# Rearranging PSUM banks for group norm, attention values and the output projection, with later convolution taps and direct waits on the AdaLN matmul count

A Trainium2 kernel in raw Bass, reviewed for correctness before it was run.

## The reference

~~~python
import math
import jax, jax.numpy as jnp
from jax import lax
import numpy as np
D_MODEL = 1024
BATCH = 1
SEQ = 256
DEPTH = 1
MIX_WIDTH = D_MODEL
HEAD_DIM = 64
ATTN_WIDTH = MIX_WIDTH // 2
N_ATTN_HEADS = ATTN_WIDTH // HEAD_DIM
CONV_WIDTH = MIX_WIDTH - ATTN_WIDTH
CONV_GROUPS = 8
CONV_KERNEL = 31
MOBA_BLOCK = 256
MOBA_TOPK = 3
Q_CHUNK = 32
N_BUCKETS = 32
MAX_DISTANCE = 1024
FFN_HIDDEN = 2816
FFN_CONV = 3
EPS = 1e-6
NEG = -1e30
kernel_name = "hymba_moba_conformer_convffn_adaln"
def rmsnorm(x, g):
    xf = x.astype(jnp.float32)
    y = xf * lax.rsqrt(jnp.mean(xf * xf, axis=-1, keepdims=True) + EPS)
    return y.astype(x.dtype) * g
def group_norm(x, g, b, groups):
    B, S, C = x.shape
    xf = x.astype(jnp.float32).reshape(B, S, groups, C // groups)
    mu = jnp.mean(xf, axis=-1, keepdims=True)
    var = jnp.mean(jnp.square(xf - mu), axis=-1, keepdims=True)
    y = ((xf - mu) * lax.rsqrt(var + EPS)).reshape(B, S, C)
    return y.astype(x.dtype) * g + b
def causal_dwconv(x, w, b):
    K, C = w.shape
    y = lax.conv_general_dilated(
        x, w[:, None, :], window_strides=(1,), padding=[(K - 1, 0)],
        dimension_numbers=("NWC", "WIO", "NWC"), feature_group_count=C)
    return y + b
def t5_bucket(dist):
    n = jnp.maximum(dist, 0)
    max_exact = N_BUCKETS // 2
    nf = jnp.maximum(n, 1).astype(jnp.float32)
    large = max_exact + (jnp.log(nf / max_exact) / math.log(MAX_DISTANCE / max_exact)
                         * (N_BUCKETS - max_exact)).astype(jnp.int32)
    large = jnp.minimum(large, N_BUCKETS - 1)
    return jnp.where(n < max_exact, n, large)
def moba_attention(q, k, v, rel_bias):
    B, H, S, hd = q.shape
    s_pad = -(-S // MOBA_BLOCK) * MOBA_BLOCK
    pad = ((0, 0), (0, 0), (0, s_pad - S), (0, 0))
    k_p = jnp.pad(k, pad)
    v_p = jnp.pad(v, pad)
    nb = s_pad // MOBA_BLOCK
    topk = min(MOBA_TOPK, nb)
    kb = k_p.reshape(B, H, nb, MOBA_BLOCK, hd)
    vb = v_p.reshape(B, H, nb, MOBA_BLOCK, hd)
    kmean = jnp.mean(kb, axis=3)
    scale = hd ** -0.5
    b_idx = jnp.arange(B)[:, None, None, None]
    h_idx = jnp.arange(H)[None, :, None, None]
    h_idx5 = jnp.arange(H)[None, :, None, None, None]
    offs = jnp.arange(MOBA_BLOCK)
    n_chunks = S // Q_CHUNK
    def chunk(ci):
        q0 = ci * Q_CHUNK
        ib = q0 // MOBA_BLOCK
        qc = lax.dynamic_slice_in_dim(q, q0, Q_CHUNK, axis=2)
        qpos = q0 + jnp.arange(Q_CHUNK)
        gate = jnp.einsum("bhqd,bhnd->bhqn", qc, kmean).astype(jnp.float32)
        gate = jnp.where(jnp.arange(nb) < ib, gate, -jnp.inf)
        _, idx = lax.top_k(gate, topk)
        valid = jnp.arange(topk) < ib
        k_sel = kb[b_idx, h_idx, idx]
        v_sel = vb[b_idx, h_idx, idx]
        s_sel = jnp.einsum("bhqd,bhqnkd->bhqnk", qc, k_sel).astype(jnp.float32) * scale
        kpos_sel = idx[..., None] * MOBA_BLOCK + offs
        bucket_sel = t5_bucket(qpos[None, None, :, None, None] - kpos_sel)
        s_sel = s_sel + rel_bias[h_idx5, bucket_sel].astype(jnp.float32)
        s_sel = jnp.where(valid[:, None], s_sel, NEG)
        k_own = lax.dynamic_slice_in_dim(k_p, ib * MOBA_BLOCK, MOBA_BLOCK, axis=2)
        v_own = lax.dynamic_slice_in_dim(v_p, ib * MOBA_BLOCK, MOBA_BLOCK, axis=2)
        s_own = jnp.einsum("bhqd,bhkd->bhqk", qc, k_own).astype(jnp.float32) * scale
        d_own = qpos[:, None] - (ib * MOBA_BLOCK + offs)[None, :]
        s_own = s_own + rel_bias[:, t5_bucket(d_own)][None].astype(jnp.float32)
        s_own = jnp.where(d_own >= 0, s_own, NEG)
        s_all = jnp.concatenate(
            [s_sel.reshape(B, H, Q_CHUNK, topk * MOBA_BLOCK), s_own], axis=-1)
        p = jax.nn.softmax(s_all, axis=-1).astype(v.dtype)
        p_sel = p[..., :topk * MOBA_BLOCK].reshape(B, H, Q_CHUNK, topk, MOBA_BLOCK)
        p_own = p[..., topk * MOBA_BLOCK:]
        return (jnp.einsum("bhqnk,bhqnkd->bhqd", p_sel, v_sel)
                + jnp.einsum("bhqk,bhkd->bhqd", p_own, v_own))
    out = lax.map(chunk, jnp.arange(n_chunks))
    return out.transpose(1, 0, 3, 2, 4).reshape(B, S, H, hd)
def setup_inputs(seed: int = 0) -> dict:
    key = jax.random.key(seed)
    ks = jax.random.split(key, 20)
    D, F = D_MODEL, FFN_HIDDEN
    n_in = 3 * ATTN_WIDTH + 2 * CONV_WIDTH
    nrm = jax.random.normal
    f32 = jnp.float32
    return {
        "x": nrm(ks[0], (BATCH, SEQ, D), f32),
        "c": nrm(ks[1], (BATCH, D), f32),
        "rel_bias": 0.5 * nrm(ks[2], (N_ATTN_HEADS, N_BUCKETS), f32),
        "ada_w": 0.5 * D ** -0.5 * nrm(ks[3], (DEPTH, D, 6 * D), f32),
        "ada_b": 0.02 * nrm(ks[4], (DEPTH, 6 * D), f32),
        "norm1_g": 1.0 + 0.05 * nrm(ks[5], (DEPTH, D), f32),
        "w_in": D ** -0.5 * nrm(ks[6], (DEPTH, D, n_in), f32),
        "q_norm_g": 1.0 + 0.05 * nrm(ks[7], (DEPTH, HEAD_DIM), f32),
        "k_norm_g": 1.0 + 0.05 * nrm(ks[8], (DEPTH, HEAD_DIM), f32),
        "conv_dw_w": CONV_KERNEL ** -0.5 * nrm(ks[9], (DEPTH, CONV_KERNEL, CONV_WIDTH), f32),
        "conv_dw_b": 0.02 * nrm(ks[10], (DEPTH, CONV_WIDTH), f32),
        "conv_norm_g": 1.0 + 0.05 * nrm(ks[11], (DEPTH, CONV_WIDTH), f32),
        "conv_norm_b": 0.02 * nrm(ks[12], (DEPTH, CONV_WIDTH), f32),
        "w_out": MIX_WIDTH ** -0.5 * nrm(ks[13], (DEPTH, MIX_WIDTH, D), f32),
        "norm2_g": 1.0 + 0.05 * nrm(ks[14], (DEPTH, D), f32),
        "w_up": D ** -0.5 * nrm(ks[15], (DEPTH, D, 2 * F), f32),
        "ffn_dw_w": FFN_CONV ** -0.5 * nrm(ks[16], (DEPTH, FFN_CONV, 2 * F), f32),
        "ffn_dw_b": 0.02 * nrm(ks[17], (DEPTH, 2 * F), f32),
        "w_down": F ** -0.5 * nrm(ks[18], (DEPTH, F, D), f32),
    }
def reference(x, c, rel_bias, ada_w, ada_b, norm1_g, w_in, q_norm_g, k_norm_g,
              conv_dw_w, conv_dw_b, conv_norm_g, conv_norm_b, w_out, norm2_g,
              w_up, ffn_dw_w, ffn_dw_b, w_down):
    B, S, D = x.shape
    H, hd = N_ATTN_HEADS, HEAD_DIM
    sc = jax.nn.silu(c)
    for l in range(DEPTH):
        mod = sc @ ada_w[l] + ada_b[l]
        sh1, sc1, g1, sh2, sc2, g2 = [m[:, None, :] for m in jnp.split(mod, 6, axis=-1)]
        xn = rmsnorm(x, norm1_g[l]) * (1.0 + sc1) + sh1
        proj = xn @ w_in[l]
        q, k, v, ca, cg = jnp.split(
            proj, np.cumsum([ATTN_WIDTH] * 3 + [CONV_WIDTH]).tolist(), axis=-1)
        q = rmsnorm(q.reshape(B, S, H, hd), q_norm_g[l]).transpose(0, 2, 1, 3)
        k = rmsnorm(k.reshape(B, S, H, hd), k_norm_g[l]).transpose(0, 2, 1, 3)
        v = v.reshape(B, S, H, hd).transpose(0, 2, 1, 3)
        y_attn = moba_attention(q, k, v, rel_bias).reshape(B, S, ATTN_WIDTH)
        a = ca * jax.nn.sigmoid(cg)
        a = causal_dwconv(a, conv_dw_w[l], conv_dw_b[l])
        a = jax.nn.silu(group_norm(a, conv_norm_g[l], conv_norm_b[l], CONV_GROUPS))
        y_mix = jnp.concatenate([y_attn, a], axis=-1) @ w_out[l]
        x = x + g1 * y_mix
        xn2 = rmsnorm(x, norm2_g[l]) * (1.0 + sc2) + sh2
        h = causal_dwconv(xn2 @ w_up[l], ffn_dw_w[l], ffn_dw_b[l])
        u, g = jnp.split(h, 2, axis=-1)
        x = x + g2 * ((jax.nn.silu(g) * u) @ w_down[l])
    return x
_drawn_inputs = setup_inputs
def setup_inputs(seed=0):
    import zlib
    import numpy as np
    out = dict(_drawn_inputs(seed))
    spreads = {}
    factors = {'rel_bias': 2.933,
     'ada_b': 2.775,
     'norm1_g': 6.585,
     'q_norm_g': 8.0,
     'k_norm_g': 8.0,
     'conv_dw_b': 8.0,
     'conv_norm_g': 7.189,
     'conv_norm_b': 29.733,
     'norm2_g': 3.757,
     'ffn_dw_b': 8.0}
    for name, (base, spread) in spreads.items():
        noise = np.random.default_rng([zlib.crc32(name.encode()), seed]).standard_normal(out[name].shape)
        drawn = base * np.exp(spread * noise) if base else spread * noise
        out[name] = __import__('jax').numpy.asarray(drawn.astype(out[name].dtype))
    for name, factor in factors.items():
        out[name] = (out[name] * factor).astype(out[name].dtype)
    return out
~~~

## The kernel before

This version passed the check below.

Parts that the change does not touch are left out, as marked.

~~~python
import math
from contextlib import ExitStack
import numpy as np
import concourse.bass as bass
from concourse import mybir
D_MODEL, SEQ = 1024, 256
HEADS, HEAD_DIM = 8, 64
CONV_TAPS, FFN_TAPS = 31, 3
FFN_HIDDEN = 2816
N_BUCKETS, MAX_DISTANCE = 32, 1024
EPS, NEG = 1e-6, -1e30
P = 128
KT = D_MODEL // P
ST = SEQ // P
CT = D_MODEL // 2 // P
FT = FFN_HIDDEN // P
SLOT = 2048
ADA_GROUPS = [(0, 1, 2, 3), (4, 5, 10, 11), (6, 7, 8, 9)]
UP_DOWN = [("up", 0), ("up", 1)]
for _i in range(FT // 2):
    if _i + 1 < FT // 2:
        UP_DOWN += [("up", 2 * _i + 2), ("up", 2 * _i + 3)]
    UP_DOWN += [("down", _i)]
ADA_AFTER = {("conv", 2): 1, ("conv", 3): 1, ("qk", 0): 1, ("qk", 1): 1, ("qk", 2): 1, ("qk", 3): 2}
ADA_AT_HEAD = (2, 2, 1)
SHARED_K = 3
FIRST = 2
STREAM = [("ada", 0), ("conv", 0), ("ada", 1), ("ada", 2), ("conv", 1),
# ... lines 29 to 36 left out
ADA_LATE = range(_ada, 3 * KT)
STREAM += [("ada", n) for n in ADA_LATE] + [("out", j) for j in range(4)] + UP_DOWN
OUT_TILES = [0, 1, 4, 5, 6, 7, 2, 3]
SPLIT = [x for x in STREAM if x[0] != "ada"]
POOL_LOW = range(3, 10)
AT = {x: n for n, x in enumerate(STREAM)}
SP_AT = {x: m for m, x in enumerate(SPLIT)}
RAW, PARTS = 6, 3
PIECE = SLOT // 4
POOL_FROM = 1280
COLS = {}
# ... lines 48 to 53 left out
N_COLS = _at
TAPS = [(t, i) for p in (0, 2) for i in range(CONV_TAPS) for t in (p, p + 1)]
PAIR_TAPS = (len(TAPS) // 2, len(TAPS))
CONV_BANK = (7, 3)
# ... lines 58 to 65 left out
def hymba_layer(nc, stream, x_t, x_rows, cols_in, ada_b_gates, rel_bias, out):
    f32, f32r = mybir.dt.float32, mybir.dt.float32r
    ALU, ACT = mybir.AluOpType, mybir.ActivationFunctionType
    toeplitz_rows = nc.dram_tensor("toeplitz_rows", [HEADS, 384], f32, kind="Internal").ap()
    ctx = ExitStack()
    with ctx:
        def sb(name, shape, dt=f32):
            return ctx.enter_context(nc.sbuf_tensor(name, shape, dt))
        def sem(name):
            return ctx.enter_context(nc.semaphore(name))
        bank = [ctx.enter_context(nc.psum_tensor(f"bank{i}", [P, 512], f32)) for i in range(8)]
# ... lines 77 to 139 left out
        norm1_copied, norm1_turned, norm1_read, norm1_scale = (
            sem(s) for s in ("norm1_copied", "norm1_turned", "norm1_read", "norm1_scale"))
        pool_step, ones_ready, consts_ready = sem("pool_step"), sem("ones_ready"), sem("consts_ready")
        ada_used, w_used = sem("ada_used"), sem("w_used")
        lo_rest = sem("lo_rest")
        hi_piece, lo_piece = sem("hi_piece"), sem("lo_piece")
        hi_done, lo_done = sem("hi_done"), sem("lo_done")
        silu_c_ready, xsq_left, xsq_right, ssq_ready, rms_ready = (
            sem(s) for s in ("silu_c_ready", "xsq_left", "xsq_right", "ssq_ready", "rms_ready"))
        mod_done, mod_rows_ready, mod_cols_ready = sem("mod_done"), sem("mod_rows_ready"), sem("mod_cols_ready")
        mod_cols_read = sem("mod_cols_read")
        gate_bc, gate_ready, gate2_ready = sem("gate_bc"), sem("gate_ready"), sem("gate2_ready")
        xn_full, xn_hi, xn_lo, xn_lo_pool = (sem(s) for s in ("xn_full", "xn_hi", "xn_lo", "xn_lo_pool"))
        sig_ready, glu_ready = sem("sig_ready"), sem("glu_ready")
        tap = sem("tap")
        qk_raw, qk_sq_ready, qk_ssq, qk_std, qk_inverted, qk_turned, qk_rs, qk_bc, qk_normed = (
            sem(s) for s in ("qk_raw", "qk_sq_ready", "qk_ssq", "qk_std", "qk_inverted", "qk_turned", "qk_rs", "qk_bc", "qk_normed"))
        v_ready, rinv_ready, xhat_ready, mixed = sem("v_ready"), sem("rinv_ready"), sem("xhat_ready"), sem("mixed")
        scores, biased, peaked, exped, inverted, normed, turned, turned_copied, attended, att_hi, att_lo = (
# ... lines 159 to 177 left out
        def arrived(eng, kind, i):
            n = AT[kind, i]
            eng.wait_ge(raw_ready[n % RAW], 16 * (n // RAW + 1))
        def parts(m):
            return w_hi[:, m % PARTS, :], w_lo[:, m % PARTS, :]
        def conv_sum(j):
            return bank[CONV_BANK[j // 2]][:, (j % 2) * SEQ:(j % 2) * SEQ + SEQ]
        POOL_LOWS = 5
        ROWS = [(0, P, P), (P, 384, 0)]
        GN_BANK = (6, 5)
        OUT_BANK = 4
        HIGH_AT_HEAD = {0: SP_AT["out", 0], 2: SP_AT["out", 1], 4: SP_AT["out", 2], 5: SP_AT["out", 3], 6: SP_AT["up", 0]}
        LOW_AT_HEAD = {1: SP_AT["out", 0], 4: SP_AT["out", 1], 5: SP_AT["out", 2], 6: SP_AT["out", 3], 7: SP_AT["up", 0]}
        block = ctx.enter_context(nc.Block())
        @block.sync
        def _(sp):
            sp.dma_start(xt[:, 0:KT // 2, :], x_t[:, 0:KT // 2, :]).then_inc(xt_left, 16)
            sp.dma_start(xt[:, KT // 2:, :], x_t[:, KT // 2:, :]).then_inc(xt_right, 16)
            sp.dma_start(cols[:, :], cols_in).then_inc(cols_ready, 16)
            for n, (kind, i) in enumerate(STREAM):
                if n >= RAW:
                    k0, i0 = STREAM[n - RAW]
                    if k0 == "ada":
                        sp.wait_ge(ada_used, i0 + 1)
                    else:
                        sp.wait_ge(lo_done, SP_AT[k0, i0] + 1)
                        if SP_AT[k0, i0] in POOL_LOW:
                            sp.wait_ge(lo_rest, POOL_LOW.index(SP_AT[k0, i0]) + 1)
                sp.dma_start(raw[:, n % RAW, :], stream[n]).then_inc(raw_ready[n % RAW], 16)
                if (kind, i) == ("v", 1):
# ... lines 208 to 289 left out
        def _(act):
# ... lines 291 to 332 left out
            def conv_gate(j):
                act.wait_ge(w_used, SP_AT["conv", j] + 1)
                if j >= 2:
                    act.wait_ge(glu_ready, j - 1)
                nc.scalar.activation(glu_gate[:, j % 2, :], bank[j % 2][:, 0:SEQ], ACT.Sigmoid).then_inc(sig_ready, 1)
            def qk_raw_out(j):
                act.wait_ge(w_used, SP_AT["qk", j] + 1)
                nc.scalar.activation(qk[:, j, :], bank[j % 2][:, :], ACT.Copy).then_inc(qk_raw, 1)
                if j >= 2:
                    act.wait_ge(qk_ssq, j - 1)
# ... lines 343 to 362 left out
                    nc.scalar.activation(prob[:, h % 3, a:b], prob[:, h % 3, a:b], ACT.Exp, bias=npeak[:, n:n + 1],
                                         accum_out=total[:, n:n + 1]).then_inc(exped, 1)
            def turn_copy(h):
                act.wait_ge(turned, h + 1)
                if h >= 2:
                    act.wait_ge(attended, h - 1)
                nc.scalar.activation(prob_t[:, h % 2, :], bank[2][:, 0:384], ACT.Copy).then_inc(turned_copied, 1)
            def att_hi_part(j):
                act.wait_ge(attended, 2 * j + 2)
                nc.scalar.activation(act_hi[:, j, :], bank[3][:, 0:SEQ], ACT.Copy).then_inc(att_hi, 1)
            def gn_deviation():
                act.wait_ge(gn_ssq, 1)
                nc.scalar.activation(gn_stat[:, :], bank[6][:, 0:ST * 8], ACT.Sqrt, scale=1.0 / 64,
                                     bias=eps[:, :]).then_inc(gn_std, 1)
            def gn_swish():
                for j in range(CT):
                    act.wait_ge(gn_scaled, j + 1)
                    nc.scalar.activation(xmod[:, CT + j, :], conv[:, j, :], ACT.Silu, bias=col("gn_b", j)).then_inc(gn_silu, 1)
            nc.scalar.activation(half2[:, 0:1], eps[:, :], ACT.Exp)
            act.wait_ge(w_used, SP_AT["v", 1] + 1)
            for t in range(ST):
                nc.scalar.activation(v[:, t, :], bank[4 + t][:, :], ACT.Copy).then_inc(v_ready, 1)
            exps(0)
            for h in range(HEADS):
# ... lines 387 to 400 left out
            for i in range(2 * ST):
                t = i // 2
                if i == 2 * ST - 1:
# ... lines 404 to 407 left out
                    break
                act.wait_ge(x2_right if i % 2 else x2_left, i // 2 + 1)
                nc.scalar.activation(xmod[:, 2 * i:2 * i + 2, :].rearrange("p a b -> p (a b)"),
                                     xr[:, i // 2, (i % 2) * 512:(i % 2) * 512 + 512], ACT.Square,
# ... lines 412 to 458 left out
        def _(dve):
            def split_lo(m):
# ... lines 461 to 464 left out
                if m >= PARTS:
                    dve.wait_ge(w_used, m - PARTS + 1)
                cut = slice(0, POOL_FROM if m in POOL_LOW else SLOT)
                nc.vector.tensor_tensor(w_lo[:, m % PARTS, cut], slot(*SPLIT[m])[:, cut],
                                        w_hi[:, m % PARTS, cut].bitcast(f32), ALU.subtract).then_inc(lo_done, 1)
            dve.wait_ge(xt_right, 16)
            nc.vector.tensor_tensor(xmod[:, KT // 2:, :], xt[:, KT // 2:, :], xt[:, KT // 2:, :], ALU.mult).then_inc(xsq_right, 1)
            dve.wait_ge(rms_ready, 1)
            nc.vector.reciprocal(rinv[:, :], rms[:, :]).then_inc(rinv_ready, 1)
# ... lines 474 to 490 left out
            def norm1_columns(k):
                dve.wait_ge(norm1_turned, k + 1)
                columns = bank[6 + k % 2]
                nc.vector.tensor_tensor(shift[:, 0, k:k + 1], columns[:, 2 * k:2 * k + 1], col("sh1_b", k), ALU.add)
                nc.vector.tensor_tensor(scale[:, 0, k:k + 1], columns[:, 2 * k + 1:2 * k + 2], col("sc1_b", k),
                                        ALU.add).then_inc(norm1_read, 1)
                dve.wait_ge(norm1_read, k + 1)
                nc.vector.scalar_tensor_tensor(scale[:, 0, k:k + 1], scale[:, 0, k:k + 1], 1.0, col("norm1_g", k), ALU.add,
                                               ALU.mult).then_inc(norm1_scale, 1)
                dve.wait_ge(norm1_scale, k + 1)
            def mod_rows_out():
                dve.wait_ge(mod_done, 2)
                nc.vector.tensor_copy(mod_rows[:, :], bank[7][:, :]).then_inc(mod_rows_ready, 1)
            def norm2_columns():
                dve.wait_ge(mod_cols_ready, 1)
                turned_rows = bank[4][:, :].rearrange("p (j q r) -> p q j r", j=4, q=4)
                nc.vector.tensor_tensor(shift[:, 1, :].rearrange("p (q j) -> p q j", q=2), turned_rows[:, 0:2, :, 0],
                                        cols_of("sh2_b").rearrange("p (q j) -> p q j", q=2), ALU.add)
                nc.vector.tensor_tensor(scale[:, 1, :].rearrange("p (q j) -> p q j", q=2), turned_rows[:, 2:4, :, 0],
                                        cols_of("sc2_b").rearrange("p (q j) -> p q j", q=2), ALU.add).then_inc(mod_cols_read, 1)
                dve.wait_ge(mod_cols_read, 1)
                nc.vector.scalar_tensor_tensor(scale[:, 1, :], scale[:, 1, :], 1.0, cols_of("norm2_g"), ALU.add,
                                               ALU.mult).then_inc(mod_cols_read, 1)
                dve.wait_ge(mod_cols_read, 2)
            for k in range(KT):
                nc.vector.tensor_tensor(xt[:, k, :], xt[:, k, :], rinv[:, :], ALU.mult).then_inc(xhat_ready, 1)
                norm1_columns(k)
                dve.wait_ge(xhat_ready, k + 1)
                nc.vector.tensor_scalar(xmod[:, k, :], xt[:, k, :], scale[:, 0, k:k + 1], shift[:, 0, k:k + 1],
                                        ALU.mult, ALU.add).then_inc(xn_full, 1)
                if k >= POOL_LOWS:
                    xn_low(k)
# ... lines 523 to 528 left out
            done_taps, glus = [0], [0]
            def taps(n):
                for n_tap in range(done_taps[0], min(done_taps[0] + n, len(TAPS))):
                    j, i = TAPS[n_tap]
# ... lines 533 to 539 left out
                    else:
                        dve.wait_ge(tap, TAPS.index((j, i - 1)) + 1)
                        to = conv_sum(j) if i < CONV_TAPS - 1 else conv[:, j, :]
                        nc.vector.scalar_tensor_tensor(to, glu[:, j, i:i + SEQ], w, conv_sum(j),
                                                       ALU.mult, ALU.add).then_inc(tap, 1)
                    done_taps[0] = n_tap + 1
            def after(m):
                kind, j = SPLIT[m]
                if kind == "conv":
                    dve.wait_ge(sig_ready, j + 1)
                    nc.vector.tensor_tensor(glu[:, j, CONV_TAPS - 1:], bank[4 + j if j < FIRST else j % 2][:, SEQ:2 * SEQ],
                                            glu_gate[:, j % 2, :], ALU.mult).then_inc(glu_ready, 1)
                    glus[0] += 1
            dve.wait_ge(consts_ready, 1)
            for m in range(SP_AT["v", 0] + 1):
                if m >= 1:
                    after(m - 1)
                if 1 <= m <= SP_AT["v", 1] - 2:
                    split_lo(m + 2)
                if 2 <= m:
                    taps(14)
            def gn_centre(g):
                dve.wait_ge(gn_mean, g + 1)
                dve.wait_ge(tap, PAIR_TAPS[g])
                both = conv[:, 2 * g:2 * g + 2, :].rearrange("p a b -> p (a b)")
                nc.vector.tensor_tensor(both, both, bank[GN_BANK[g]][:, :], ALU.subtract).then_inc(gn_centred, 1)
            def gn_scale():
                dve.wait_ge(gn_sq, 2)
                for j in range(CT):
                    dve.wait_ge(gn_bc, j // 2 + 1)
                    half = slice((j % 2) * SEQ, (j % 2) * SEQ + SEQ)
                    nc.vector.scalar_tensor_tensor(conv[:, j, :], conv[:, j, :], col("gn_g", j),
                                                   bank[GN_BANK[j // 2]][:, half], ALU.mult, ALU.mult).then_inc(gn_scaled, 1)
            def mix_parts():
                for j in range(CT):
                    dve.wait_ge(gn_silu, j + 1)
                    nc.vector.tensor_copy(act_hi[:, CT + j, :], xmod[:, CT + j, :]).then_inc(mix_hi, 1)
                for j in range(CT):
                    dve.wait_ge(mix_hi, j + 1)
                    nc.vector.tensor_tensor(act_lo[:, CT + j, :], xmod[:, CT + j, :], act_hi[:, CT + j, :].bitcast(f32),
                                            ALU.subtract).then_inc(mix_lo, 1)
            def qk_normalise(j):
                dve.wait_ge(qk_bc, j + 1)
                dve.wait_ge(qk_raw, j + 1)
                for part, gain in enumerate((q_gain[:, :], col("k_g"))):
                    cut = slice(part * SEQ, (part + 1) * SEQ)
                    nc.vector.scalar_tensor_tensor(qk[:, j, cut], qk[:, j, cut], gain, bank[j % 2][:, cut], ALU.mult,
                                                   ALU.mult).then_inc(qk_normed, 1)
            dve.wait_ge(qk_std, 1)
            nc.vector.reciprocal(qk_inv[:, :], qk_stat[:, :]).then_inc(qk_inverted, 1)
            taps(4)
            dve.wait_ge(qk_turned, 1)
            nc.vector.tensor_copy(qk_rstd[:, :], bank[6][0:16, SEQ:2 * SEQ]).then_inc(qk_rs, 1)
            taps(len(TAPS))
            qk_normalise(0)
            qk_normalise(1)
            dve.wait_ge(mod_done, 1)
            dve.wait_ge(gates_b_ready, 16)
            nc.vector.tensor_tensor(gates_b[:, :], bank[2][:, :], gates_b[:, :], ALU.add).then_inc(mod_rows_ready, 1)
            qk_normalise(2)
            qk_normalise(3)
            def add_bias(h):
                dve.wait_ge(scores, h + 1)
                if h >= 3:
                    dve.wait_ge(turned, h - 2)
                for t, (a, b, c) in enumerate(ROWS):
                    n = 2 * h + t
                    nc.vector.tensor_tensor_reduce(prob[:, h % 3, a:b], bank[h % 2][:, a:b], bias[:, h, SEQ - 1 - c::-1],
                                                   1.0, 2 * NEG, ALU.add, ALU.max, peak[:, n:n + 1]).then_inc(biased, 1)
                dve.wait_ge(biased, 2 * h + 2)
                nc.vector.tensor_scalar(npeak[:, 2 * h:2 * h + 2], peak[:, 2 * h:2 * h + 2], -1.0, None,
                                        ALU.mult).then_inc(peaked, 1)
            def normalise(h):
                dve.wait_ge(exped, 2 * h + 2)
                nc.vector.reciprocal(rtotal[:, 2 * h:2 * h + 2], total[:, 2 * h:2 * h + 2]).then_inc(inverted, 1)
                dve.wait_ge(inverted, h + 1)
                for t, (a, b, _) in enumerate(ROWS):
                    n = 2 * h + t
                    last = nc.vector.tensor_scalar(prob[:, h % 3, a:b], prob[:, h % 3, a:b], rtotal[:, n:n + 1], None,
                                                   ALU.mult)
                last.then_inc(normed, 1)
            def att_lo_part(j):
                dve.wait_ge(att_hi, j + 1)
                nc.vector.tensor_tensor(act_lo[:, j, :], bank[3][:, 0:SEQ], act_hi[:, j, :].bitcast(f32),
                                        ALU.subtract).then_inc(att_lo, 1)
            dve.wait_ge(bias_ready, 16)
            add_bias(0)
            add_bias(1)
            for h in range(HEADS):
                normalise(h)
                if h == 4:
                    gn_scale()
                if h == 0:
                    gn_centre(0)
                    gn_centre(1)
                elif h + 1 < HEADS:
                    add_bias(h + 1)
                if h in (1, 2):
                    dve.wait_ge(gate_bc, h)
                    nc.vector.tensor_copy(gate[:, 0, h * 512 - 512:h * 512], bank[4][:, :]).then_inc(gate_ready, 1)
                if h == 2:
                    dve.wait_ge(gn_std, 1)
                    nc.vector.reciprocal(gn_inv[:, :], gn_stat[:, :]).then_inc(gn_inverted, 1)
                    mod_rows_out()
                elif h == 3:
                    dve.wait_ge(gn_turned, 1)
                    nc.vector.tensor_copy(gn_rstd[:, :], bank[6][0:8, SEQ:2 * SEQ]).then_inc(gn_rs, 1)
# ... lines 647 to 654 left out
            dve.wait_ge(xr_ready, 16)
            def x2_diagonal(t):
                dve.wait_ge(x2_std, t + 1)
                nc.vector.reciprocal(rinv2[:, t:t + 1], rms2[:, t:t + 1]).then_inc(x2_rs, 1)
                dve.wait_ge(x2_rs, t + 1)
                nc.vector.tensor_scalar(diag[:, t, :], ident[:, :], rinv2[:, t:t + 1], None, ALU.mult).then_inc(x2_diag, 1)
            def gated_mixer(i):
                half = slice((i % 2) * 512, (i % 2) * 512 + 512)
                dve.wait_ge(mixed, i + 1)
                nc.vector.tensor_tensor(tmp[:, i, :], bank[OUT_BANK + i][:, :], gate[:, 0, half], ALU.mult).then_inc(x2_part, 1)
            for t in range(ST):
                gated_mixer(2 * t)
                gated_mixer(2 * t + 1)
                if t == 1:
                    x2_diagonal(0)
                dve.wait_ge(x2_part, 2 * t + 2)
                nc.vector.tensor_tensor(xr[:, t, 512:], xr[:, t, 512:], tmp[:, 2 * t + 1, :], ALU.add).then_inc(x2_right, 1)
            dve.wait_ge(x2_right, ST)
            nc.vector.tensor_tensor_reduce(out_rows[:, 2 * ST - 1, :], xr[:, ST - 1, 512:], xr[:, ST - 1, 512:], 1.0, 0.0,
                                           ALU.mult, ALU.add, ssq2[:, 2 * ST - 1:]).then_inc(x2_sq_last, 1)
            x2_diagonal(1)
            split_lo(SP_AT["up", 1])
            for k in range(KT):
                dve.wait_ge(xn2_full, k + 1)
                nc.vector.tensor_copy(act_hi[:, k, :], xt[:, k, :]).then_inc(xn2_hi, 1)
                if k % 2 == 1:
                    dve.wait_ge(xn2_hi, k)
                    nc.vector.tensor_tensor(act_lo[:, k - 1, :], xt[:, k - 1, :], act_hi[:, k - 1, :].bitcast(f32),
                                            ALU.subtract).then_inc(xn2_lo, 1)
            def earlier_taps(t):
                for g in range(2):
                    dve.wait_ge(tap2, 2 * t + g + 1)
                    nc.vector.scalar_tensor_tensor(ug[:, t % 2, g, 1:], bank[4 + 2 * (t % 2) + g][:, 0:SEQ - 1],
                                                   col("ffn_w", (g * FT + t) * FFN_TAPS + 1), ug[:, t % 2, g, 1:],
                                                   ALU.mult, ALU.add).then_inc(tap1, 1)
                for g in range(2):
                    dve.wait_ge(tap1, 2 * t + g + 1)
                    nc.vector.scalar_tensor_tensor(ug[:, t % 2, g, 2:], bank[4 + 2 * (t % 2) + g][:, 0:SEQ - 2],
                                                   col("ffn_w", (g * FT + t) * FFN_TAPS), ug[:, t % 2, g, 2:],
                                                   ALU.mult, ALU.add).then_inc(tap0, 1)
            def gate_hidden(t):
                dve.wait_ge(gated, t + 1)
                if t >= 2:
                    dve.wait_ge(hid_lo_ready, t - 1)
                nc.vector.tensor_tensor(hid[:, t % 2, :], ug[:, t % 2, 0, :], silu_g[:, t % 2, :],
                                        ALU.mult).then_inc(hidden, 1)
            def hid_low(t):
                dve.wait_ge(hid_hi_ready, t + 1)
                if t >= 4:
                    dve.wait_ge(w_used, SP_AT["down", t // 2 - 2] + 1)
                nc.vector.tensor_tensor(hid_lo[:, t % 4, :], hid[:, t % 2, :], hid_hi[:, t % 4, :].bitcast(f32),
                                        ALU.subtract).then_inc(hid_lo_ready, 1)
# ... lines 707 to 716 left out
            for i in range(2 * ST - 1):
                half = slice((i % 2) * 512, (i % 2) * 512 + 512)
                dve.wait_ge(down_done, i + 1)
                if i == 2:
                    dve.wait_ge(out_ready, 1)
                nc.vector.tensor_tensor(tmp[:, i % 2, :], bank[i][:, :], gate[:, 1, half], ALU.mult).then_inc(out_part, 1)
                dve.wait_ge(out_part, i + 1)
                nc.vector.tensor_tensor(out_rows[:, i, :], xr[:, i // 2, half], tmp[:, i % 2, :], ALU.add).then_inc(out_ready, 1)
            dve.wait_ge(down_done, 2 * ST)
            dve.wait_ge(out_ready, 2)
            for a in (0, 256):
                nc.vector.tensor_tensor(tmp[:, 1, a:a + 256], bank[2 * ST - 1][:, a:a + 256], gate[:, 1, 512 + a:768 + a],
                                        ALU.mult).then_inc(out_part, 1)
            dve.wait_ge(out_part, 2 * ST + 1)
            nc.vector.tensor_tensor(out_rows[:, 2 * ST - 1, 256:], xr[:, ST - 1, 768:], tmp[:, 1, 256:],
                                    ALU.add).then_inc(out_ready, 1)
        @block.tensor
        def _(pe):
            def product(o, stat, mov, first, last):
                (sh, sl), (mh, ml) = stat, mov
                nc.tensor.matmul(o, sh, mh, start=first, stop=False)
                nc.tensor.matmul(o, sh, ml, start=False, stop=False)
                return nc.tensor.matmul(o, sl, mh, start=False, stop=last)
            def weights(m, a, n):
                hi, lo = parts(m)
                return hi[:, a:a + n], lo[:, a:a + n]
            def acts(k, a, n):
                return act_hi[:, k, a:a + n], act_lo[:, k, a:a + n]
            def ready(m):
# ... lines 746 to 749 left out
            def ada(n, to):
                arrived(pe, "ada", n)
                k = n % KT
                if n == 2 * KT:
                    pe.wait_ge(tap, PAIR_TAPS[0])
                for q in range(4):
                    last = nc.tensor.matmul(bank[to][32 * q:32 * q + 32, :], silu_c[:, k:k + 1].to_broadcast([P, 32]),
                                            slot("ada", n)[:, 512 * q:512 * q + 512], start=(k == 0), stop=(k == KT - 1))
                last.then_inc(ada_used, 1)
            def ada_end(groups):
                pe.wait_ge(ada_used, groups * KT)
                nc.tensor.transpose(bank[7 if groups == 2 else 5][:, SEQ:SEQ + P], ident[:, :], ident[:, :]).then_inc(mod_done, 1)
            def turn_mod_rows(to):
                for j in range(4):
                    last = nc.tensor.transpose(bank[to][:, j * P:(j + 1) * P], mod_rows[:, j * P:(j + 1) * P], ident[:, :])
                last.then_inc(mod_cols_ready, 1)
            def keep_clock(n, to):
                for _ in range(n):
                    nc.tensor.transpose(bank[to][:, 0:P], ident[:, :], ident[:, :])
            pe.wait_ge(ones_ready, 1)
            for _ in range(8):
                nc.tensor.matmul(bank[3][:, 0:P], ones[:, :], ones[:, :], start=True, stop=True)
            for k in range(KT):
                pe.wait_ge(xsq_left if k < KT // 2 else xsq_right, 1)
                last = nc.tensor.matmul(bank[7][:, 0:SEQ], ones[:, :], xmod[:, k, :], start=(k == 0), stop=(k == KT - 1))
            last.then_inc(ssq_ready, 1)
            def ada_rows(k):
# ... lines 777 to 779 left out
                for i in range(2):
                    for q in range(4):
                        kk = 2 * q + i
                        last = nc.tensor.matmul(bank[2 + k % 2][32 * q:32 * q + 32, 0:2 * P],
                                                silu_c[:, kk:kk + 1].to_broadcast([P, 32]),
                                                slot("ada", k)[:, 2 * P * kk:2 * P * (kk + 1)], start=(i == 0), stop=(i == 1))
                last.then_inc(ada_used, 1)
            def ada_columns(k):
                pe.wait_ge(norm1_copied, k + 1)
# ... lines 789 to 882 left out
            def qk_spread(j):
# ... lines 884 to 891 left out
                last.then_inc(qk_bc, 1)
            def gn_means(g):
                pe.wait_ge(tap, PAIR_TAPS[g])
                for c in range(2):
                    last = nc.tensor.matmul(bank[GN_BANK[g]][:, c * SEQ:(c + 1) * SEQ], half_mean[:, :],
                                            conv[:, 2 * g + c, :], start=True, stop=True)
                last.then_inc(gn_mean, 1)
            def gn_squares():
                for c in range(CT):
                    pe.wait_ge(gn_sq, c // 2 + 1)
# ... lines 902 to 922 left out
                for k in range(KT // 2):
                    kk = i * KT // 2 + k
                    last = product(bank[4 + t][:, :], acts(kk, t * P, P), weights(m, k * 512, 512),
                                   kk == 0, kk == KT - 1)
                return last
            def late_ada(n):
                for _ in range(n):
                    ada(ada_at[0], 2 if ada_at[0] < 2 * KT else 7)
                    ada_at[0] += 1
                    if ada_at[0] == 2 * KT:
                        ada_end(2)
            v_half(0, 0)
            qk_squares(CT - 1)
            v_half(0, 1).then_inc(w_used, 1)
            qk_turn()
            if ada_at[0] == 2 * KT:
                ada_end(2)
            late_ada(3)
            qk_spread(0)
            qk_spread(1)
            v_half(1, 0)
            late_ada(1)
            qk_spread(2)
            qk_spread(3)
            v_half(1, 1).then_inc(w_used, 1)
            def head_scores(h):
                j, r = h // 2, slice(64 * (h % 2), 64 * (h % 2) + 64)
                pe.wait_ge(qk_normed, max(2 * (j + 1), 2 * CT if h < 2 else 0))
                if h >= 2:
                    pe.wait_ge(biased, 2 * (h - 1))
                for t, (a, b, _) in enumerate(ROWS):
# ... lines 954 to 960 left out
                for t in range(3):
                    last = nc.tensor.transpose(bank[2][:, t * P:(t + 1) * P], prob[:, h % 3, t * P:(t + 1) * P],
                                               ident[:, :])
                last.then_inc(turned, 1)
            def head_values(h):
                pe.wait_ge(turned_copied, h + 1)
                r = slice(64 * (h % 2), 64 * (h % 2) + 64)
                if h % 2 == 0 and h >= 2:
                    pe.wait_ge(att_lo, h // 2)
                nc.tensor.matmul(bank[3][r, 0:SEQ], v[:, 0, h * 64:(h + 1) * 64], prob_t[:, h % 2, 0:SEQ],
                                 start=True, stop=False)
                nc.tensor.matmul(bank[3][r, P:SEQ], v[:, 1, h * 64:(h + 1) * 64], prob_t[:, h % 2, SEQ:384],
                                 start=False, stop=True).then_inc(attended, 1)
            def spread_gate(n):
                nc.tensor.matmul(bank[4 if n < 2 else 2 + n][:, :], ones[32 * n:32 * n + 1, :],
                                 gates_b[32 * n:32 * n + 1, :], start=True, stop=True,
                                 tile_position=(32 * n, 0)).then_inc(gate_bc, 1)
            def out_part(i, banks=range(2 * ST)):
                m, k = SP_AT["out", i // 2], OUT_TILES[i]
                ready(m)
                if k >= CT:
                    pe.wait_ge(mix_lo, k - CT + 1)
                else:
                    pe.wait_ge(att_lo, k + 1)
                for b in banks:
                    t, n = b // 2, b % 2
                    last = product(bank[OUT_BANK + b][:, :], acts(k, t * P, P),
                                   weights(m, (i % 2) * D_MODEL + n * 512, 512), i == 0, i == KT - 1)
                return last
            head_scores(0)
            head_scores(1)
            gn_means(0)
            pe.wait_ge(v_ready, ST)
            gn_means(1)
            for h in range(HEADS):
                if 1 < h + 1 < HEADS:
                    head_scores(h + 1)
                head_turn(h)
                if h == 0:
                    spread_gate(0)
                elif h == 1:
                    gn_squares()
                elif h == 2:
                    pe.wait_ge(gate_ready, 1)
                    spread_gate(1)
                elif h == 3:
                    pe.wait_ge(mod_rows_ready, 2)
                    pe.wait_ge(gate_ready, 2)
                    turn_mod_rows(4)
                    keep_clock(7, 5)
                    gn_spread()
                elif h == 4:
                    pe.wait_ge(mod_cols_read, 2)
                    out_part(0, [0, 3])
                    pe.wait_ge(gn_scaled, CT)
                    out_part(0, [1, 2])
                elif h == 5:
                    out_part(1).then_inc(w_used, 1)
                    out_part(2)
                elif h == 6:
                    out_part(3).then_inc(w_used, 1)
                    out_part(4)
                else:
                    out_part(5).then_inc(w_used, 1)
                if h < len(ADA_AT_HEAD):
                    late_ada(ADA_AT_HEAD[h])
                    if h == len(ADA_AT_HEAD) - 1:
                        ada_end(3)
                head_values(h)
                if h == 2:
                    gn_turn()
            for t in range(ST):
                out_part(6, [2 * t, 2 * t + 1])
                for b in (2 * t, 2 * t + 1):
                    out_part(7, [b]).then_inc(mixed, 1)
            nc.tensor.transpose(bank[3][:, 0:P], ident[:, :], ident[:, :]).then_inc(w_used, 1)
            for n in range(2):
                pe.wait_ge(x2_part, n + 1)
                spread_gate(2 + n)
            pe.wait_ge(biased, 2 * HEADS)
            pe.wait_ge(att_lo, CT)
            for t in range(ST):
                pe.wait_ge(x2_diag, t + 1)
                pe.wait_ge(x2_left, t + 1)
                pe.wait_ge(x2_right, t + 1)
                for k in range(KT):
                    last = nc.tensor.matmul(bank[k // 2][:, (k % 2) * SEQ + t * P:(k % 2) * SEQ + (t + 1) * P],
                                            xr[:, t, k * P:(k + 1) * P], diag[:, t, :], start=True, stop=True)
                    if t == ST - 1:
                        last.then_inc(x2_turned, 1)
            def up_pair():
                for t in range(2):
                    ready(SP_AT["up", t])
                pe.wait_ge(gate2_ready, 2)
                pe.wait_ge(x2_part, 2 * ST)
                def step(t, k):
                    for g in range(2):
# ... lines 1058 to 1060 left out
                for k in range(SHARED_K):
                    pe.wait_ge(xn2_lo_pool if k % 2 else xn2_lo, k // 2 + 1)
                    for t in range(2):
                        step(t, k)
                for k in range(SHARED_K, KT):
                    pe.wait_ge(xn2_lo_pool if k % 2 else xn2_lo, k // 2 + 1)
                    last = step(0, k)
                last.then_inc(w_used, 1)
                for k in range(SHARED_K, KT):
                    last = step(1, k)
                last.then_inc(w_used, 1)
            def up(t):
                m = SP_AT["up", t]
                ready(m)
                pe.wait_ge(tap0, 2 * (t - 1))
                for g in range(2):
                    for k in range(KT):
                        last = product(bank[4 + 2 * (t % 2) + g][:, 0:SEQ], weights(m, k * 2 * P + g * P, P),
                                       acts(k, 0, SEQ), k == 0, k == KT - 1)
                last.then_inc(w_used, 1)
            def down(i):
                m = SP_AT["down", i]
# ... lines 1083 to 1100 left out
def _layout(x, c, rel_bias, ada_w, ada_b, norm1_g, w_in, q_norm_g, k_norm_g, conv_dw_w, conv_dw_b, conv_norm_g,
# ... lines 1102 to 1135 left out
    parts = {
# ... lines 1137 to 1142 left out
        "q_g": np.tile(a["q_norm_g"][0], 2)[:, None], "k_g": np.tile(a["k_norm_g"][0], 2)[:, None],
# ... lines 1144 to 1154 left out
def kernel(**inputs):
# ... lines 1156 to 1159 left out
    for name, a in _layout(**inputs).items():
        a = np.ascontiguousarray(a)
        arrays[f"in_{name}"] = a
        args.append(nc.dram_tensor(f"in_{name}", a.shape, mybir.dt.from_np(a.dtype), kind="ExternalInput").ap())
    out = nc.dram_tensor("out_0", (ST, P, D_MODEL), mybir.dt.float32, kind="ExternalOutput").ap()
# ... lines 1165 to 1168 left out
~~~

## The change

The change lets the last depthwise-convolution taps run inside the attention phase instead of delaying the q/k normalisation. To allow this, the second group-norm pair stays in bank 3, where its convolution sums already live. Attention values move to bank 5, and the output projection uses banks 4, 3, 6 and 7. The dummy transposes behind `mod_done` are removed, and the Vector engine waits on `ada_used` instead.

~~~diff
--- before.py
+++ after.py
@@ -145,9 +145,9 @@
         hi_piece, lo_piece = sem("hi_piece"), sem("lo_piece")
         hi_done, lo_done = sem("hi_done"), sem("lo_done")
         silu_c_ready, xsq_left, xsq_right, ssq_ready, rms_ready = (
             sem(s) for s in ("silu_c_ready", "xsq_left", "xsq_right", "ssq_ready", "rms_ready"))
-        mod_done, mod_rows_ready, mod_cols_ready = sem("mod_done"), sem("mod_rows_ready"), sem("mod_cols_ready")
+        mod_rows_ready, mod_cols_ready = sem("mod_rows_ready"), sem("mod_cols_ready")
         mod_cols_read = sem("mod_cols_read")
         gate_bc, gate_ready, gate2_ready = sem("gate_bc"), sem("gate_ready"), sem("gate2_ready")
         xn_full, xn_hi, xn_lo, xn_lo_pool = (sem(s) for s in ("xn_full", "xn_hi", "xn_lo", "xn_lo_pool"))
         sig_ready, glu_ready = sem("sig_ready"), sem("glu_ready")
@@ -183,10 +183,10 @@
         def conv_sum(j):
             return bank[CONV_BANK[j // 2]][:, (j % 2) * SEQ:(j % 2) * SEQ + SEQ]
         POOL_LOWS = 5
         ROWS = [(0, P, P), (P, 384, 0)]
-        GN_BANK = (6, 5)
-        OUT_BANK = 4
+        GN_BANK = (6, 3)
+        OUT_BANK = (4, 3, 6, 7)
         HIGH_AT_HEAD = {0: SP_AT["out", 0], 2: SP_AT["out", 1], 4: SP_AT["out", 2], 5: SP_AT["out", 3], 6: SP_AT["up", 0]}
         LOW_AT_HEAD = {1: SP_AT["out", 0], 4: SP_AT["out", 1], 5: SP_AT["out", 2], 6: SP_AT["out", 3], 7: SP_AT["up", 0]}
         block = ctx.enter_context(nc.Block())
         @block.sync
@@ -368,9 +368,9 @@
                     act.wait_ge(attended, h - 1)
                 nc.scalar.activation(prob_t[:, h % 2, :], bank[2][:, 0:384], ACT.Copy).then_inc(turned_copied, 1)
             def att_hi_part(j):
                 act.wait_ge(attended, 2 * j + 2)
-                nc.scalar.activation(act_hi[:, j, :], bank[3][:, 0:SEQ], ACT.Copy).then_inc(att_hi, 1)
+                nc.scalar.activation(act_hi[:, j, :], bank[5][:, 0:SEQ], ACT.Copy).then_inc(att_hi, 1)
             def gn_deviation():
                 act.wait_ge(gn_ssq, 1)
                 nc.scalar.activation(gn_stat[:, :], bank[6][:, 0:ST * 8], ACT.Sqrt, scale=1.0 / 64,
                                      bias=eps[:, :]).then_inc(gn_std, 1)
@@ -498,9 +498,9 @@
                 nc.vector.scalar_tensor_tensor(scale[:, 0, k:k + 1], scale[:, 0, k:k + 1], 1.0, col("norm1_g", k), ALU.add,
                                                ALU.mult).then_inc(norm1_scale, 1)
                 dve.wait_ge(norm1_scale, k + 1)
             def mod_rows_out():
-                dve.wait_ge(mod_done, 2)
+                dve.wait_ge(ada_used, 3 * KT)
                 nc.vector.tensor_copy(mod_rows[:, :], bank[7][:, :]).then_inc(mod_rows_ready, 1)
             def norm2_columns():
                 dve.wait_ge(mod_cols_ready, 1)
                 turned_rows = bank[4][:, :].rearrange("p (j q r) -> p q j r", j=4, q=4)
@@ -555,10 +555,12 @@
                 if m >= 1:
                     after(m - 1)
                 if 1 <= m <= SP_AT["v", 1] - 2:
                     split_lo(m + 2)
-                if 2 <= m:
+                if 2 <= m < SP_AT["v", 0]:
                     taps(14)
+                elif m == SP_AT["v", 0]:
+                    taps(13)
             def gn_centre(g):
                 dve.wait_ge(gn_mean, g + 1)
                 dve.wait_ge(tap, PAIR_TAPS[g])
                 both = conv[:, 2 * g:2 * g + 2, :].rearrange("p a b -> p (a b)")
@@ -589,16 +591,18 @@
             nc.vector.reciprocal(qk_inv[:, :], qk_stat[:, :]).then_inc(qk_inverted, 1)
             taps(4)
             dve.wait_ge(qk_turned, 1)
             nc.vector.tensor_copy(qk_rstd[:, :], bank[6][0:16, SEQ:2 * SEQ]).then_inc(qk_rs, 1)
-            taps(len(TAPS))
+            taps(7)
             qk_normalise(0)
             qk_normalise(1)
-            dve.wait_ge(mod_done, 1)
+            dve.wait_ge(ada_used, 2 * KT)
             dve.wait_ge(gates_b_ready, 16)
             nc.vector.tensor_tensor(gates_b[:, :], bank[2][:, :], gates_b[:, :], ALU.add).then_inc(mod_rows_ready, 1)
+            taps(9)
             qk_normalise(2)
             qk_normalise(3)
+            taps(4)
             def add_bias(h):
                 dve.wait_ge(scores, h + 1)
                 if h >= 3:
                     dve.wait_ge(turned, h - 2)
@@ -619,9 +623,9 @@
                                                    ALU.mult)
                 last.then_inc(normed, 1)
             def att_lo_part(j):
                 dve.wait_ge(att_hi, j + 1)
-                nc.vector.tensor_tensor(act_lo[:, j, :], bank[3][:, 0:SEQ], act_hi[:, j, :].bitcast(f32),
+                nc.vector.tensor_tensor(act_lo[:, j, :], bank[5][:, 0:SEQ], act_hi[:, j, :].bitcast(f32),
                                         ALU.subtract).then_inc(att_lo, 1)
             dve.wait_ge(bias_ready, 16)
             add_bias(0)
             add_bias(1)
@@ -630,11 +634,14 @@
                 if h == 4:
                     gn_scale()
                 if h == 0:
                     gn_centre(0)
-                    gn_centre(1)
                 elif h + 1 < HEADS:
                     add_bias(h + 1)
+                if h == 0:
+                    taps(len(TAPS))
+                elif h == 1:
+                    gn_centre(1)
                 if h in (1, 2):
                     dve.wait_ge(gate_bc, h)
                     nc.vector.tensor_copy(gate[:, 0, h * 512 - 512:h * 512], bank[4][:, :]).then_inc(gate_ready, 1)
                 if h == 2:
@@ -660,9 +667,9 @@
                 nc.vector.tensor_scalar(diag[:, t, :], ident[:, :], rinv2[:, t:t + 1], None, ALU.mult).then_inc(x2_diag, 1)
             def gated_mixer(i):
                 half = slice((i % 2) * 512, (i % 2) * 512 + 512)
                 dve.wait_ge(mixed, i + 1)
-                nc.vector.tensor_tensor(tmp[:, i, :], bank[OUT_BANK + i][:, :], gate[:, 0, half], ALU.mult).then_inc(x2_part, 1)
+                nc.vector.tensor_tensor(tmp[:, i, :], bank[OUT_BANK[i]][:, :], gate[:, 0, half], ALU.mult).then_inc(x2_part, 1)
             for t in range(ST):
                 gated_mixer(2 * t)
                 gated_mixer(2 * t + 1)
                 if t == 1:
@@ -755,11 +762,8 @@
                 for q in range(4):
                     last = nc.tensor.matmul(bank[to][32 * q:32 * q + 32, :], silu_c[:, k:k + 1].to_broadcast([P, 32]),
                                             slot("ada", n)[:, 512 * q:512 * q + 512], start=(k == 0), stop=(k == KT - 1))
                 last.then_inc(ada_used, 1)
-            def ada_end(groups):
-                pe.wait_ge(ada_used, groups * KT)
-                nc.tensor.transpose(bank[7 if groups == 2 else 5][:, SEQ:SEQ + P], ident[:, :], ident[:, :]).then_inc(mod_done, 1)
             def turn_mod_rows(to):
                 for j in range(4):
                     last = nc.tensor.transpose(bank[to][:, j * P:(j + 1) * P], mod_rows[:, j * P:(j + 1) * P], ident[:, :])
                 last.then_inc(mod_cols_ready, 1)
@@ -928,21 +932,17 @@
             def late_ada(n):
                 for _ in range(n):
                     ada(ada_at[0], 2 if ada_at[0] < 2 * KT else 7)
                     ada_at[0] += 1
-                    if ada_at[0] == 2 * KT:
-                        ada_end(2)
             v_half(0, 0)
             qk_squares(CT - 1)
             v_half(0, 1).then_inc(w_used, 1)
             qk_turn()
-            if ada_at[0] == 2 * KT:
-                ada_end(2)
-            late_ada(3)
+            late_ada(2)
             qk_spread(0)
             qk_spread(1)
             v_half(1, 0)
-            late_ada(1)
+            late_ada(2)
             qk_spread(2)
             qk_spread(3)
             v_half(1, 1).then_inc(w_used, 1)
             def head_scores(h):
@@ -966,11 +966,11 @@
                 pe.wait_ge(turned_copied, h + 1)
                 r = slice(64 * (h % 2), 64 * (h % 2) + 64)
                 if h % 2 == 0 and h >= 2:
                     pe.wait_ge(att_lo, h // 2)
-                nc.tensor.matmul(bank[3][r, 0:SEQ], v[:, 0, h * 64:(h + 1) * 64], prob_t[:, h % 2, 0:SEQ],
+                nc.tensor.matmul(bank[5][r, 0:SEQ], v[:, 0, h * 64:(h + 1) * 64], prob_t[:, h % 2, 0:SEQ],
                                  start=True, stop=False)
-                nc.tensor.matmul(bank[3][r, P:SEQ], v[:, 1, h * 64:(h + 1) * 64], prob_t[:, h % 2, SEQ:384],
+                nc.tensor.matmul(bank[5][r, P:SEQ], v[:, 1, h * 64:(h + 1) * 64], prob_t[:, h % 2, SEQ:384],
                                  start=False, stop=True).then_inc(attended, 1)
             def spread_gate(n):
                 nc.tensor.matmul(bank[4 if n < 2 else 2 + n][:, :], ones[32 * n:32 * n + 1, :],
                                  gates_b[32 * n:32 * n + 1, :], start=True, stop=True,
@@ -983,32 +983,29 @@
                 else:
                     pe.wait_ge(att_lo, k + 1)
                 for b in banks:
                     t, n = b // 2, b % 2
-                    last = product(bank[OUT_BANK + b][:, :], acts(k, t * P, P),
+                    last = product(bank[OUT_BANK[b]][:, :], acts(k, t * P, P),
                                    weights(m, (i % 2) * D_MODEL + n * 512, 512), i == 0, i == KT - 1)
                 return last
             head_scores(0)
             head_scores(1)
             gn_means(0)
             pe.wait_ge(v_ready, ST)
-            gn_means(1)
             for h in range(HEADS):
                 if 1 < h + 1 < HEADS:
                     head_scores(h + 1)
                 head_turn(h)
                 if h == 0:
                     spread_gate(0)
-                elif h == 1:
-                    gn_squares()
                 elif h == 2:
                     pe.wait_ge(gate_ready, 1)
                     spread_gate(1)
                 elif h == 3:
                     pe.wait_ge(mod_rows_ready, 2)
                     pe.wait_ge(gate_ready, 2)
                     turn_mod_rows(4)
-                    keep_clock(7, 5)
+                    keep_clock(7, 7)
                     gn_spread()
                 elif h == 4:
                     pe.wait_ge(mod_cols_read, 2)
                     out_part(0, [0, 3])
@@ -1019,27 +1016,29 @@
                     out_part(2)
                 elif h == 6:
                     out_part(3).then_inc(w_used, 1)
                     out_part(4)
-                else:
+                elif h == 7:
                     out_part(5).then_inc(w_used, 1)
                 if h < len(ADA_AT_HEAD):
                     late_ada(ADA_AT_HEAD[h])
-                    if h == len(ADA_AT_HEAD) - 1:
-                        ada_end(3)
+                if h == 0:
+                    gn_means(1)
+                elif h == 1:
+                    gn_squares()
                 head_values(h)
                 if h == 2:
                     gn_turn()
             for t in range(ST):
                 out_part(6, [2 * t, 2 * t + 1])
                 for b in (2 * t, 2 * t + 1):
                     out_part(7, [b]).then_inc(mixed, 1)
-            nc.tensor.transpose(bank[3][:, 0:P], ident[:, :], ident[:, :]).then_inc(w_used, 1)
+            nc.tensor.transpose(bank[2][:, 0:P], ident[:, :], ident[:, :]).then_inc(w_used, 1)
+            pe.wait_ge(att_lo, CT)
             for n in range(2):
                 pe.wait_ge(x2_part, n + 1)
                 spread_gate(2 + n)
             pe.wait_ge(biased, 2 * HEADS)
-            pe.wait_ge(att_lo, CT)
             for t in range(ST):
                 pe.wait_ge(x2_diag, t + 1)
                 pe.wait_ge(x2_left, t + 1)
                 pe.wait_ge(x2_right, t + 1)
~~~

## The check

The check is the build for the chip, then a run in the instruction-level simulator with its race detector on. The run must end, and the outputs must be finite and agree with the reference within bounds. The ways it can end:

A. it passes
B. a data race: two accesses to the same memory (SBUF, PSUM or DRAM) that nothing orders, a PSUM bank conflict among them
C. a semaphore race: a wait that different increments can meet, or an increment or clear that is not ordered with a wait and can change what the wait sees
D. deadlock or hang: instructions wait on each other for ever, whether the build finds the cycle, the simulator stops, or the run times out
E. NaN or inf turns up in an output or on the way
F. wrong values: finite, but they differ from the reference by more than the check allows
G. a read of memory that was never written or still holds another tile's data, or an access out of bounds
H. the build refuses the kernel: no space, an operand or instruction that the hardware rules do not allow, or a check of the builder such as low-precision accumulation
I. the chip stops the program with an error

## The review, before the run

**Bank 3 (least trusted).** It holds the sums of channels 2 and 3 until tap 124, then `gn_means(1)`, `gn_spread`, the output projection and the x2 transposes.
- Tap budget: six trips of 14 (84), then 13, 4, 7, 9 and 4 reach 121. `taps(len(TAPS))` at head 0 does the last three. This assumes `SP_AT["v", 0]` is 8, but the final call completes 124 regardless.
- `gn_means(1)` keeps `pe.wait_ge(tap, PAIR_TAPS[g])`, so PE cannot overwrite live sums.
- `gn_centre(1)` reads after `gn_mean` 2. The chain through `gn_sq`, `gn_squares` and `gn_rs` orders that read before `gn_spread`.
- `out_part(0, [1, 2])` writes banks 3 and 6 only after `pe.wait_ge(gn_scaled, CT)`, so both group-norm banks have been read.
- The x2 transposes reuse bank 3 after `x2_part` 2, which is `gated_mixer(1)`, the reader of `OUT_BANK[1]`.

**Bank 5.** The V copy is closed by `pe.wait_ge(v_ready, ST)`, which stays ahead of the head loop. `head_values`, `att_hi_part` and `att_lo_part` all moved together, and even heads still wait for `att_lo`. `keep_clock` at head 3 and the output projection no longer touch the bank. `spread_gate(3)` writes it after `pe.wait_ge(att_lo, CT)`, now placed before that loop; `att_lo_part` itself waits for ACT's read.

**Banks 2, 4, 6, 7.**
- The w_used transpose now goes to bank 2. `head_values(7)` has waited for `turned_copied` 8, so ACT has finished reading it.
- `keep_clock(7, 7)` follows `mod_rows_ready` 2, after DVE has copied bank 7. `out_part(0, [0, 3])` then starts bank 7 afresh in PE order.
- Bank 4 is held by `gate_ready`, `mod_cols_read` and `x2_part` as before.
- `up_pair` takes banks 4–7 after `x2_part` 4 and `gate2_ready` 2.

**`ada_used` in place of `mod_done`.** Only PE increments it, once per tile, on the last of the tile's matmuls. By the Trainium skill's "TensorE: Matmul & The Clock Gate", matmuls complete in program order, so 16 covers all of bank 2 and 24 all of bank 7. The norm1 rows have no other visible completion semaphore, so their copy appears to use the same pattern already. Late tiles still total nine: 2+2 before attention and 2+2+1 in the heads. Tile 15 runs before `qk_spread(0)`, so DVE's wait for 16 cannot be circular. Tile 16 needs tap 62, reached well before.

**Gate rows.** `spread_gate(0)` has no direct wait on `gates_b`. `head_scores(0)` needs `qk_normed` 8, and the `gates_b` add still precedes `qk_normalise(2)` on DVE. That also closes DVE's read of bank 2 before `head_turn(0)`.

**Deadlock.** At head 0, PE waits in `gn_means(1)` for tap 124. DVE reaches it after `normalise(0)` and `gn_centre(0)`, which need only earlier PE work and `exps(0)`. At head 1, DVE runs `normalise(1)`, `add_bias(2)` and `gn_centre(1)`. Score 3 is issued at PE head 1, after `head_values(0)`. PE reaches `gn_squares` after `head_turn(1)`, so its wait for `gn_sq` 2 can be met. A cycle would need the squaring engine to wait for `gn_centred` 2 before `turn_copy(0)`. That code is hidden, but no squaring function stands beside `gn_deviation` on ACT, so it is probably on Pool.

**Stream ring.** With six slots, tiles 17 and 18 need only tiles 13 and 14 consumed, if the hidden stream lines follow `ADA_AFTER`. Moving tile 17 behind `v_half(1, 0)` is harmless.

**Build and numerics.** Both visible uses of `OUT_BANK` index the tuple; all visible `mod_done` and `ada_end` uses are gone. The arithmetic is unchanged. Each new bank's first matmul has `start=True`, so stale accumulation bits do not matter. The remaining doubt is hidden code that names bank 5 directly or relies on the taps finishing earlier.

A 0.87, B 0.05, C 0.01, D 0.03, E 0.005, F 0.015, G 0.005, H 0.01, I 0.005

Forecast: A

## The result

The version passed the check. It also gave the right result on a Trainium2 chip.

## An earlier try

An earlier version of this change deadlocked:

~~~text
DeadlockException: Deadlock detected!
simulate(): machine quiescent with 12 timeline(s) still parked — deadlock:
  core 0 I-1332: parked on SemWait { wait: SyncWait { sync_type: semaphore, id: 160, ant_name: Some("scores"), wait_mode: sem_ge_imm, wait_value: Some(4), wait_reg: None }, receive_overhead_ns: 11 }
  core 0 I-134: parked on SemWait { wait: SyncWait { sync_type: semaphore, id: 122, ant_name: Some("ada_used"), wait_mode: sem_ge_imm, wait_value: Some(22), wait_reg: None }, receive_overhead_ns: 0 }
  core 0 I-2734: parked on SemWait { wait: SyncWait { sync_type: semaphore, id: 128, ant_name: Some("lo_done"), wait_mode: sem_ge_imm, wait_value: Some(13), wait_reg: None }, receive_overhead_ns: 12 }
  core 0 I-332: parked on SemWait { wait: SyncWait { sync_type: semaphore, id: 109, ant_name: Some("xr_ready"), wait_mode: sem_ge_imm, wait_value: Some(16), wait_reg: None }, receive_overhead_ns: 8 }
  core 0 I-4498: parked on DeviceAcquire { device: Engine { engine: Activation, component: WAIT_STAGE }, role: OTHER, parts: DeviceParts { mask: 65535, mode: 0 } }
[cut]
~~~

From that version to this one:

~~~diff
--- before.py
+++ after.py
@@ -998,32 +998,32 @@
                 if h == 0:
                     spread_gate(0)
                 elif h == 2:
                     pe.wait_ge(gate_ready, 1)
                     spread_gate(1)
                 elif h == 3:
                     pe.wait_ge(mod_rows_ready, 2)
                     pe.wait_ge(gate_ready, 2)
                     turn_mod_rows(4)
-                    keep_clock(7, 2)
+                    keep_clock(7, 7)
                     gn_spread()
                 elif h == 4:
                     pe.wait_ge(mod_cols_read, 2)
                     out_part(0, [0, 3])
                     pe.wait_ge(gn_scaled, CT)
                     out_part(0, [1, 2])
                 elif h == 5:
                     out_part(1).then_inc(w_used, 1)
                     out_part(2)
                 elif h == 6:
                     out_part(3).then_inc(w_used, 1)
                     out_part(4)
-                else:
+                elif h == 7:
                     out_part(5).then_inc(w_used, 1)
                 if h < len(ADA_AT_HEAD):
                     late_ada(ADA_AT_HEAD[h])
                 if h == 0:
                     gn_means(1)
                 elif h == 1:
                     gn_squares()
                 head_values(h)
                 if h == 2:
~~~

## Why

**The earlier try fixes one point.** Two edits separate it from this version: `else:` became `elif h == 7:`, and `keep_clock(7, 2)` became `keep_clock(7, 7)`. Before the change, the Tensor chain had `elif h == 1: gn_squares()`, so `else` caught only head 7. With that branch moved below, `else` caught head 1 as well.

- In the earlier try, PE at head 1 issues `head_scores(2)` and `head_turn(1)`, then `out_part(5)`. `late_ada`, `gn_squares` and the next trip's `head_scores(3)` all come later on PE.
- `out_part(5)` uses tile `("out", 2)`. The 1024 x 2560 `w_in` fills ten slots of 128 x 2048, so `SP_AT["out", 2]` is 12 and its low part is `lo_done` 13. The report parks on exactly that value.
- `LOW_AT_HEAD` puts that low part at Vector head 5. Earlier, at Vector head 2, `add_bias(3)` waits for `scores` 4. PE's `head_scores(3)`, which gives it, is behind `out_part(5)`.
- So PE waits for a split that is later on Vector, and Vector waits for a score that is later on PE.
- `ada_used` 22 agrees. Heads 0, 1 and 2 take tiles 19-20, 21-22 and 23, so a count stuck below 22 puts PE no further than the first tile of `late_ada` at head 1. Sync's slot wait then stays parked.

The report's four `SemWait` lines name no engine and the report is cut, and `ready` and the use of `LOW_AT_HEAD` are left out, but the three values agree. With `elif h == 7:`, head 1 goes straight on to `late_ada` and `gn_squares`.

**Bank 2 at head 3.** ACT copies `bank[2][:, 0:384]` after `turned`. The earlier `keep_clock(7, 2)` would have written `bank[2][:, 0:P]` before PE waits for `turned_copied` in `head_values(3)`. Nothing orders the two, so a race is expected. The deadlock came at head 1, so this was not run. In this version bank 7 is free there: `pe.wait_ge(mod_rows_ready, 2)` means `mod_rows_out` has read it.

**Bank 3.** `pe.wait_ge(tap, PAIR_TAPS[g])` makes `gn_means(1)` wait for tap 124, so no live convolution sum is overwritten. Vector issues the last taps at head 0, after `normalise(0)` and `gn_centre(0)`, which need `exps(0)` and, of PE, only work that stands ahead of `gn_means(1)`. `gn_centre(1)` moved to head 1. Left ahead of `taps(len(TAPS))`, it would wait for `gn_mean` 2, which needs tap 124, which Vector issues only afterwards: a deadlock (not run). `pe.wait_ge(gn_scaled, CT)` then guards the reuse by the output projection.

**Bank 5.** `pe.wait_ge(v_ready, ST)` closes ACT's copies of V. Before `spread_gate(3)`, `pe.wait_ge(att_lo, CT)` covers the last readers. `out_part(7)` already waits for `att_lo` 4 through `OUT_TILES[7] = 3`, so the moved wait is a second guard.

**`ada_used`.** The increment sits on the last matmul of each tile: `last.then_inc(ada_used, 1)`. Waits of `2 * KT` and `3 * KT` therefore mean banks 2 and 7 are complete. The Trainium skill's "TensorE: Matmul & The Clock Gate" says matmuls complete in program order. Tile 16 overwrites bank 7 only after tap 62.

**Not settled.** No run left out a single guard of this version. The squaring step between `gn_centre` and `gn_squares` is not shown.

## On a chip

The chip also gave the right result, so a right result there is not in question. The simulator's race detector reported nothing on this version; the chip run by itself does not show that every PSUM handover holds under other timing: the Trainium skill's "PSUM — Partial Sum Buffer" says that colliding accesses to one bank and quadrant are not arbitrated, raise an error, and mostly give wrong reads or dropped writes. The guards above rest on the code, and how many chip runs were made is not shown.

## The review in hindsight

The forecast was right. What decided it was following each moved bank to its last reader, and the head 0 check that Vector reaches tap 124 through `normalise(0)` and `gn_centre(0)`, "which need only earlier PE work and `exps(0)`". The tap count of 121 plus the closing call, and the free bank 7 behind `mod_rows_ready` 2, were also correct.

There is one real gap. The deadlock paragraph says that "PE reaches `gn_squares` after `head_turn(1)`", which holds here because head 1 matches no branch of the chain. The review never names `elif h == 7:`, the line that makes it so. With a plain `else`, the sentence would read just as well while PE sat in `out_part(5)`. The diff shows both the removed `elif h == 1` and the changed `else`, so enumerating the branch for each of the eight heads would have closed this.

## What to carry to other kernels

When a branch is moved out of an `if`/`elif` chain that ends in `else`, list which branch every trip now takes: here the freed trip fell into `else` and deadlocked the earlier try. In a deadlock report, turn each parked value into a tile and a trip, and look for the cycle: which parked wait needs work that stands behind another parked wait in code order. When a filler write or an accumulator changes bank, find the last reader or writer on every other engine and the wait that orders it before the new write.
